# A change to a kernel

A Trainium2 kernel in Tile. Each change is traced through the code before it is run; then its result is given, and at the end why.

## The inputs

From the reference program:

~~~python
D_MODEL = 1024
BATCH = 1
SEQ = 2048
DEPTH = 1
D_PLE = 256
A_HEADS = 4
A_DK = 128
A_DV = 128
A_WIDTH = A_HEADS * A_DK
B_HEADS = 8
B_DH = 64
B_WIDTH = B_HEADS * B_DH
D_MIX = A_WIDTH + B_WIDTH
IN_WIDTHS = (A_WIDTH, A_WIDTH, A_HEADS * A_DV, A_HEADS * A_DV,
             B_WIDTH, B_WIDTH, B_WIDTH, B_WIDTH)
D_IN = sum(IN_WIDTHS)
CHUNK = 64
Q_BLOCK = 128
EPS = 1e-6
kernel_name = "hymba_hgrn2_stickbreaking_trunk"
_first_inputs = setup_inputs
_narrow_inputs = setup_inputs
_drawn_inputs = setup_inputs
def setup_inputs(seed: int = 0) -> dict:
    key = jax.random.key(seed)
    ks = jax.random.split(key, 14)
    f32 = jnp.float32
    nrm = lambda k, shape, s: jax.random.normal(k, shape, f32) * s
    return {
        "x": nrm(ks[0], (BATCH, SEQ, D_MODEL), 1.0),
        "p": nrm(ks[1], (DEPTH, BATCH, SEQ, D_PLE), 1.0),
        "norm_mix": 1.0 + nrm(ks[2], (DEPTH, D_MODEL), 0.02),
        "w_in": nrm(ks[3], (DEPTH, D_MODEL, D_IN), D_MODEL ** -0.5),
        "a_out_norm": 1.0 + nrm(ks[4], (DEPTH, A_HEADS * A_DV), 0.02),
        "b_out_norm": 1.0 + nrm(ks[5], (DEPTH, B_WIDTH), 0.02),
        "w_out": nrm(ks[6], (DEPTH, D_MIX, D_MODEL), 0.5 * D_MIX ** -0.5),
        "lb_logits": nrm(ks[7], (DEPTH, A_WIDTH), 0.1),
        "ple_gate_norm": 1.0 + nrm(ks[8], (DEPTH, D_MODEL), 0.02),
        "w_ple_gate": nrm(ks[9], (DEPTH, D_MODEL, D_MODEL), D_MODEL ** -0.5),
        "w_ple_proj": nrm(ks[10], (DEPTH, D_PLE, D_MODEL), D_PLE ** -0.5),
        "ple_post_norm": 1.0 + nrm(ks[11], (DEPTH, D_MODEL), 0.02),
        "final_norm": 1.0 + nrm(ks[12], (D_MODEL,), 0.02),
    }
def setup_inputs(seed=0):
    import zlib
    import numpy as np
    out = dict(_first_inputs(seed))
    spreads = {}
    factors = {}
    for name, (base, spread) in spreads.items():
        noise = np.random.default_rng([zlib.crc32(name.encode()), seed]).standard_normal(out[name].shape)
        drawn = base * np.exp(spread * noise) if base else spread * noise
        out[name] = __import__('jax').numpy.asarray(drawn.astype(out[name].dtype))
    for name, factor in factors.items():
        out[name] = (out[name] * factor).astype(out[name].dtype)
    return out
def setup_inputs(seed=0):
    out = dict(_narrow_inputs(seed))
    wider = {'norm_mix': 7.94,
     'a_out_norm': 12.0,
     'b_out_norm': 12.0,
     'ple_gate_norm': 12.0,
     'ple_post_norm': 6.91,
     'final_norm': 3.25}
    for name, times in wider.items():
        mean = out[name].mean()
        out[name] = (mean + times * (out[name] - mean)).astype(out[name].dtype)
    return out
def setup_inputs(seed=0):
    import zlib
    import numpy as np
    out = dict(_drawn_inputs(seed))
    spreads = {}
    factors = {}
    for name, (base, spread) in spreads.items():
        noise = np.random.default_rng([zlib.crc32(name.encode()), seed]).standard_normal(out[name].shape)
        drawn = base * np.exp(spread * noise) if base else spread * noise
        out[name] = __import__('jax').numpy.asarray(drawn.astype(out[name].dtype))
    for name, factor in factors.items():
        out[name] = (out[name] * factor).astype(out[name].dtype)
    return out
~~~

## The kernel

This version passes the check below.

~~~python
from contextlib import ExitStack
import concourse.bass as bass
import concourse.tile as tile
from concourse import mybir
from concourse.masks import make_identity
from concourse._compat import with_exitstack
F32 = mybir.dt.float32
F16 = mybir.dt.float16
I32 = mybir.dt.int32
I16 = mybir.dt.int16
AF = mybir.ActivationFunctionType
ALU = mybir.AluOpType
PSUM = bass.MemoryType.PSUM
DRAM = bass.MemoryType.DRAM
P = 128
D = 1024
KD = D // P
CH = 512
EPS = 1e-6
NLEV = 7
WIN = 3
WB = 320
SX, SW, SY, SQ, SK, SV, SKB, SQF, SS, SA, SH, SP = 6, 4, 1, 1, 1, 2, 8, 2, 0, 10, 0, 1
def p2(e):
    return float(2.0 ** e)
@with_exitstack
def trunk_kernel(
    ctx: ExitStack,
    tc: tile.TileContext,
    x_nat, x_t, p_t, w_in, w_out, w_gate, w_ple,
    g_mix, g_y, g_gate, lb_l, g_post, g_fin,
    out,
):
    nc = tc.nc
    S = x_nat.shape[0]
    NB = S // P
    NC = S // CH
    CB = CH // P
    W1 = WB + 1
    AX = mybir.AxisListType.X
    cst = ctx.enter_context(tc.tile_pool(name="cst", bufs=1))
    xpool = ctx.enter_context(tc.tile_pool(name="xpool", bufs=1))
    wpool = ctx.enter_context(tc.tile_pool(name="wpool", bufs=2))
    kv = ctx.enter_context(tc.tile_pool(name="kv", bufs=1))
    wk = ctx.enter_context(tc.tile_pool(name="wk", bufs=1))
    dram = ctx.enter_context(tc.tile_pool(name="dram", bufs=1, space=DRAM))
    ps_pj = ctx.enter_context(tc.tile_pool(name="ps_pj", bufs=3, space=PSUM))
    ps_a = ctx.enter_context(tc.tile_pool(name="ps_a", bufs=3, space=PSUM))
    ps_o = ctx.enter_context(tc.tile_pool(name="ps_o", bufs=1, space=PSUM))
    ps_t = ctx.enter_context(tc.tile_pool(name="ps_t", bufs=1, space=PSUM))
    BUFS = dict(jk=1, kq=2, fa=2, e0=2, e1=2, gs=3, qs0=2, qs1=2, kn=1, sc=2, y=2, kp0=1, kp1=1, qh=2, ql=2, qch=2, qcl=2,
                vh=2, vl=2,  wt=2, at=2, raw=5)
    def f32(tag, shape=(P, CH)):
        return wk.tile(list(shape), F32, name=tag + "_t", tag=tag, bufs=BUFS[tag])
    def f16(tag, shape=(P, CH)):
        return wk.tile(list(shape), F16, name=tag + "_t", tag=tag, bufs=BUFS[tag])
    def raw(name, shape=(P, CH)):
        return f32("raw", shape)
    def pa(name, shape=(P, CH)):
        return ps_a.tile(list(shape), F32, name=name, tag="a")
    def split(hi, lo, src, scale):
        nc.scalar.activation(hi, src, AF.Copy, scale=scale)
        nc.vector.scalar_tensor_tensor(lo, src, scale, hi, op0=ALU.mult, op1=ALU.subtract)
    def rsqrt(ss, n, scale, eps, post=1.0):
        v = wk.tile([P, n], F32, name="rs_v", tag=f"rs_v{n}", bufs=2)
        y = wk.tile([P, n], F32, name="rs_y", tag=f"rs_y{n}", bufs=4)
        nc.vector.tensor_scalar(v, ss, scale / post ** 2, eps / post ** 2, op0=ALU.mult, op1=ALU.add)
        nc.gpsimd.tensor_tensor(y, v, mhalf[:, 0:n], op=ALU.pow)
        return y
    def small(name, n, bufs=4):
        return wk.tile([P, n], F32, name=name, tag=name, bufs=bufs)
    ident = cst.tile([P, P], F32, name="ident")
    make_identity(nc, ident)
    ones = cst.tile([P, P], F32, name="ones")
    nc.gpsimd.memset(ones, p2(SX))
    ones16 = cst.tile([P, P], F16, name="ones16")
    nc.gpsimd.memset(ones16, p2(SQF + SKB - (SQF + 4)))
    mhalf = cst.tile([P, 8], F32, name="mhalf")
    nc.gpsimd.memset(mhalf, -0.5)
    warm = ps_t.tile([P, P], F32, name="warm", tag="t")
    for _ in range(14):
        nc.tensor.matmul(warm, ones, ones, start=True, stop=True)
    gm = cst.tile([P, KD], F32, name="gm")
    gy = cst.tile([P, KD], F32, name="gy")
    gg = cst.tile([P, KD], F32, name="gg")
    lb = cst.tile([P, 4], F32, name="lb")
    oml = cst.tile([P, 4], F32, name="oml")
    flag = cst.tile([P, 2], F32, name="flag")
    nc.gpsimd.memset(flag, 0.0)
    nc.scalar.activation(oml[:, 0:2], flag, AF.Sigmoid)
    dt_ = lambda name, shape, dt=F16: dram.tile(shape, dt, name=name)
    y_d = dt_("y_d", [S, D], F32)
    qh_d, ql_d = dt_("qh_d", [4, P, S]), dt_("ql_d", [4, P, S])
    kh_d, kl_d = dt_("kh_d", [4, P, S]), dt_("kl_d", [4, P, S])
    vh_d, vl_d = dt_("vh_d", [4, P, NB, P]), dt_("vl_d", [4, P, NB, P])
    gs_d = dt_("gs_d", [4, P, S], F32)
    class Weights:
        def __init__(self, src, gain, pool, tags):
            self.src, self.gain = src, gain
            self.h = pool.tile([P, KD, CH], F16, name="wh", tag=tags[0])
            self.l = pool.tile([P, KD, CH], F16, name="wl", tag=tags[1])
            self.r = {}
        def load(self, k, tag="raw"):
            self.r[k] = f32(tag)
            nc.sync.dma_start(self.r[k], self.src[:, k, :])
        def split(self, k):
            g = self.gain[:, k : k + 1]
            nc.scalar.activation(self.h[:, k, :], self.r[k], AF.Copy, scale=g)
            nc.vector.scalar_tensor_tensor(self.l[:, k, :], self.r[k], g, self.h[:, k, :], op0=ALU.mult, op1=ALU.subtract)
        def prepare(self, ks):
            for k in ks:
                self.load(k)
                self.split(k)
    groups = []
    for i in range(4):
        groups += [("B", i), ("A", i)]
    LAST = groups[7][1] + (4 if groups[7][0] == "B" else 0)
    order = [(g, c) for g in range(8) for c in reversed(range(NC))]
    ws = {}
    def w_new(n):
        if n < 9:
            ws[n] = Weights(w_in[n], gm, wpool, ("wh", "wl")) if n < 8 else Weights(w_out[0], gy, wpool, ("wh", "wl"))
        else:
            src, gain = {9: (w_out[1], gy), 10: (w_gate[0], gg), 11: (w_gate[1], gg)}[n]
            c = NC - 1 - (n - 9)
            tags = (f"xh{c}", f"xl{c}") if c >= 1 else (f"xe{n}h", f"xe{n}l")
            ws[n] = Weights(src, gain, xpool, tags)
    clock = [0.0]
    def mm(out_, lhsT, rhs, start, stop):
        nc.tensor.matmul(out_, lhsT, rhs, start=start, stop=stop)
        clock[0] += rhs.free_size() / 2400.0 + 0.003
    def mm3(out_, pairs):
        for n, (x_, y_) in enumerate(pairs):
            mm(out_, x_, y_, n == 0, n == len(pairs) - 1)
    def tr(out_, in_):
        nc.tensor.transpose(out_, in_, ident)
        clock[0] += 0.109
    class Task:
        def __init__(self, gen, after, early):
            self.gen, self.ready, self.unit = gen, clock[0] + after, unit[0] - early
    tasks = []
    unit = [0]
    def spawn(gen, after=0.0, early=0):
        tasks.append(Task(gen, after, early))
    def step_tasks(last):
        for t in tasks:
            if t.ready <= clock[0] and t.unit <= last:
                now, unit[0] = unit[0], t.unit
                try:
                    t.ready = clock[0] + next(t.gen)
                    t.ready = max(t.ready, clock[0])
                except StopIteration:
                    tasks.remove(t)
                unit[0] = now
                return True
        return False
    def run(stream, last):
        for _ in stream:
            while step_tasks(last):
                pass
    def drain(last):
        while [t for t in tasks if t.unit <= last]:
            if not step_tasks(last):
                clock[0] = min(t.ready for t in tasks if t.unit <= last)
    xh, xl = {}, {}
    hss = [slice(0, CH), slice(CH, D)]
    XR = (1.0 / D * p2(-2 * SX), EPS * p2(-2 * SX))
    def x_rows(c, b, hf):
        return x_nat[c * CH + b * P : c * CH + (b + 1) * P, hss[hf]]
    def x_tiles(c):
        xh[c] = xpool.tile([P, KD, CH], F16, name="xh", tag=f"xh{c}")
        xl[c] = xpool.tile([P, KD, CH], F16, name="xl", tag=f"xl{c}")
    def x_turn(c, b, hn, ln):
        for dst, src in ((xh[c], hn), (xl[c], ln)):
            nc.sync.dma_start(dst[:, :, b * P : (b + 1) * P], src, transpose=True)
    def prep_x(c):
        ss = small("ssx", CB, 2)
        hs_ = small("ssx2", 2 * CB, 2)
        for b in range(CB):
            for hf in range(2):
                xn = raw("xn")
                nc.sync.dma_start(xn, x_rows(c, b, hf))
                nc.scalar.activation(xn, xn, AF.Square, accum_out=hs_[:, 2 * b + hf : 2 * b + hf + 1])
            yield 1.0
        xt = {}
        def load_t(k):
            if k < KD and k % 2 == 0:
                pair = f32("kq", (P, 2, CH))
                nc.sync.dma_start(pair, x_t[c, :, k : k + 2, :])
                xt[k], xt[k + 1] = pair[:, 0, :], pair[:, 1, :]
        for k in range(4):
            load_t(k)
        nc.vector.tensor_reduce(ss, hs_.rearrange("p (b h) -> p b h", h=2), axis=AX, op=ALU.add)
        r = rsqrt(ss, CB, 1.0 / D, EPS)
        for b in range(CB):
            dg = wk.tile([P, P], F32, name="dg", tag="dg", bufs=2)
            nc.vector.tensor_scalar(dg, ident, r[:, b : b + 1], None, op0=ALU.mult)
            if b == 0:
                yield 3.0
                bc = pa("bc")
            nc.tensor.matmul(bc[:, b * P : (b + 1) * P], ones, dg, start=True, stop=True)
        bcs = f32("sc")
        nc.scalar.copy(bcs, bc)
        x_tiles(c)
        for k in range(KD):
            load_t(k + 4)
            xs = f32("y")
            nc.vector.tensor_tensor(xs, xt[k], bcs, op=ALU.mult)
            nc.scalar.copy(xh[c][:, k, :], xs)
            (nc.gpsimd if k % 2 else nc.vector).tensor_tensor(xl[c][:, k, :], xs, xh[c][:, k, :], op=ALU.subtract)
            yield 1.2
    def prep_first(c):
        w = ws[0]
        xs = {}
        first = f32("kq", (P, 2, CH))
        def x_load(b):
            for hf in range(2):
                xs[b, hf] = first[:, hf, :] if b == 0 else f32(("gs", "e0", "e1")[b - 1])
                nc.sync.dma_start(xs[b, hf], x_rows(c, b, hf))
        x_load(0)
        nc.sync.dma_start(gm, g_mix)
        nc.gpsimd.tensor_scalar(gm, gm, p2(SW), None, op0=ALU.mult)
        for k in range(KD):
            w.load(k, ("raw", "raw", "raw", "raw", "raw", "y", "y", "sc")[k])
            if k == 3:
                x_load(1)
        x_load(2)
        x_load(3)
        x_tiles(c)
        for b in range(CB):
            hs_ = small("ssx1", 2, 4)
            s_ = small("ss1", 1)
            for hf in range(2):
                junk = f16("wt", (P, CH))
                acc = hs_[:, hf : hf + 1]
                nc.scalar.activation(junk, xs[b, hf], AF.Square, accum_out=acc)
            nc.vector.tensor_tensor(s_, hs_[:, 0:1], hs_[:, 1:2], op=ALU.add)
            r = rsqrt(s_, 1, *XR)
            if b < 3:
                dg = wk.tile([P, P], F32, name="dg", tag="dg", bufs=2)
                nc.vector.tensor_scalar(dg, ident, r, None, op0=ALU.mult)
                for hf in range(2):
                    ps = pa("xt", (P, CB, P))
                    for j in range(CB):
                        nc.tensor.matmul(ps[:, j, :], xs[b, hf][:, j * P : (j + 1) * P], dg, start=True, stop=True)
                    ks = slice(CB * hf, CB * hf + CB)
                    split(xh[c][:, ks, b * P : (b + 1) * P], xl[c][:, ks, b * P : (b + 1) * P], ps, 1.0)
            else:
                hn, ln = f16("kq", (P, D)), f16("fa", (P, D))
                for hf in range(2):
                    split(hn[:, hss[hf]], ln[:, hss[hf]], xs[b, hf], r)
                x_turn(c, b, hn, ln)
            if b == 0:
                for k in range(KD):
                    w.split(k)
                for t, src in ((lb, lb_l), (gy, g_y), (gg, g_gate)):
                    nc.sync.dma_start(t, src)
                    if t is not lb:
                        nc.gpsimd.tensor_scalar(t, t, p2(SW), None, op0=ALU.mult)
    w_new(0)
    prep_first(NC - 1)
    sm = cst.tile([P, 4], F32, name="sm")
    tot = cst.tile([P, 4], F32, name="tot")
    nc.vector.tensor_tensor(sm, lb, lb, op=ALU.subtract)
    nc.scalar.activation(tot, sm, AF.Sigmoid, scale=-1.0)
    nc.scalar.activation(sm, sm, AF.Sigmoid)
    nc.vector.reciprocal(tot, tot)
    nc.vector.tensor_tensor(sm, sm, tot, op=ALU.mult)
    nc.vector.reciprocal(tot, sm)
    nc.vector.tensor_tensor(sm, sm, tot, op=ALU.mult)
    nc.vector.tensor_tensor(oml, sm, sm, op=ALU.subtract)
    nc.vector.tensor_scalar(oml, oml, -1.0, 1.0, op0=ALU.mult, op1=ALU.add)
    masks = cst.tile([P, NLEV, 64], F16, name="masks")
    nc.gpsimd.memset(masks, 1.0)
    for lv in range(NLEV):
        B = 1 << lv
        nb = 64 // B
        m = masks[:, lv, :] if nb == 1 else masks[:, lv, :].rearrange("p (n b) -> p n b", b=B)
        pat = lambda v: [[0, B]] if nb == 1 else [[v, nb], [0, B]]
        nc.gpsimd.affine_select(m, m, pat(-2 * B), ALU.is_ge, 0.0, base=-B, channel_multiplier=1)
        nc.gpsimd.affine_select(m, m, pat(2 * B), ALU.is_ge, 0.0, base=2 * B - 1, channel_multiplier=-1)
    reset = cst.tile([P, 2, W1], F16, name="reset")
    nc.gpsimd.memset(reset, 0.0)
    for hd in range(2):
        nc.vector.tensor_scalar(reset[:, hd, 1 : P + 1], ident, p2(SA), None, op0=ALU.mult)
    UN = p2(-SX - SW)
    def passes(w, c):
        for k in range(KD):
            for a, b in ((w.h, xh[c]), (w.h, xl[c]), (w.l, xh[c])):
                yield k, a, b
    def proj_t(w, c, cols, res, cuts=1):
        pss = [ps_pj.tile([P, CH], F32, name="pj", tag="pj") for _ in cols]
        for i in range(cuts):
            sl = slice(i * CH // cuts, (i + 1) * CH // cuts)
            for n, (k, a, b) in enumerate(passes(w, c)):
                for ps, col in zip(pss, cols):
                    mm(ps[:, sl], a[:, k, col : col + P], b[:, k, sl], n == 0, n == 3 * KD - 1)
                if n % 3 == 2:
                    yield
        res.extend(pss)
    def proj_n(w, c, half, res):
        ps = ps_pj.tile([P, 2, 256], F32, name="pj", tag="pj")
        for i in range(2):
            b0 = (half * 2 + i) * P
            for n, (k, a, b) in enumerate(passes(w, c)):
                mm(ps[:, i, :], b[:, k, b0 : b0 + P], a[:, k, 256:512], n == 0, n == 3 * KD - 1)
                if n % 6 == 5:
                    yield
        res.append(ps)
    def y_out(y, eg, c):
        dst = y_d[c * CH : (c + 1) * CH, eg * P : (eg + 1) * P]
        nc.sync.dma_start(dst.rearrange("(b p) e -> p b e", p=P), y)
    def gate_silu(gs, ps, half):
        sg = gs[:, 2 * half : 2 * half + 2, :]
        nc.scalar.activation(sg, ps[:, :, P:256], AF.Sigmoid, scale=UN)
        nc.vector.scalar_tensor_tensor(sg, ps[:, :, P:256], UN, sg, op0=ALU.mult, op1=ALU.mult)
    pending = {}
    kvt = {}
    def two_tiles(u, w, c, use):
        if u == 0:
            res = []
            yield from proj_t(w, c, [0, P], res, CB)
            for i in range(2):
                use(i, res[i])
        else:
            for i in range(2):
                res = []
                yield from proj_t(w, c, [i * P], res)
                use(i, res[0])
    def proj_A(u, g, h, c):
        w = ws[g]
        kq, f_ = f32("kq", (P, 2, CH)), f32("fa")
        k_, q_ = kq[:, 0, :], kq[:, 1, :]
        def use(i, ps):
            if i == 0:
                nc.scalar.activation(k_, ps, AF.Sigmoid, scale=-UN)
                nc.vector.tensor_scalar(k_, k_, oml[:, h : h + 1], None, op0=ALU.mult)
                nc.vector.tensor_scalar(f_, k_, -1.0, 1.0, op0=ALU.mult, op1=ALU.add)
            else:
                nc.scalar.activation(q_, ps, AF.Sigmoid, scale=UN)
                nc.vector.scalar_tensor_tensor(q_, ps, UN, q_, op0=ALU.mult, op1=ALU.mult)
        yield from two_tiles(u, w, c, use)
        vh, vl = f16("vh", (P, CB, P)), f16("vl", (P, CB, P))
        gs = f32("gs", (P, CB, P))
        for half in range(2):
            res = []
            yield from proj_n(w, c, half, res)
            s2 = slice(2 * half, 2 * half + 2)
            split(vh[:, s2, :], vl[:, s2, :], res[0][:, :, 0:P], UN * p2(SV))
            gate_silu(gs, res[0], half)
        spawn(mix_A(h, c, kq, f_, vh, vl, gs))
    def proj_B(u, g, pr, c):
        w = ws[g]
        if c == NC - 1:
            t = [kv.tile([P, KD * CH], F16, name="bkv", tag=f"bkv{i}") for i in range(3)]
            kvt["kk"] = [t[i][:, 0 : 6 * CH].rearrange("p (h s) -> p h s", h=2) for i in range(2)]
            kvt["v2"] = [t[i][:, 6 * CH :].rearrange("p (b d) -> p b d", d=P) for i in range(2)]
            kvt["v"] = [t[2][:, i * S : (i + 1) * S].rearrange("p (b d) -> p b d", d=P) for i in range(2)]
        kt = dict(kvt)
        cs = slice(c * CH, (c + 1) * CH)
        qh, ql = f16("qh"), f16("ql")
        qs = [f16(f"qs{i}") for i in range(2)]
        lo, hi = slice(0, 64), slice(64, 128)
        def use(i, ps):
            if i == 0:
                split(qh, ql, ps, UN * p2(SQ))
                for dst, src in ((qs[0][lo], qh[lo]), (qs[0][hi], ql[lo]), (qs[1][lo], ql[hi]), (qs[1][hi], qh[hi])):
                    nc.sync.dma_start(dst, src)
                nc.sync.dma_start(qh_d[pr, :, cs], qh)
                nc.sync.dma_start(ql_d[pr, :, cs], ql)
            else:
                kn = f16("kn"), f16("ql")
                split(kn[0], kn[1], ps, UN * p2(SK))
                for src, kk in zip(kn, kt["kk"]):
                    for hd, rr in enumerate((lo, hi)):
                        for part in (lo, hi):
                            nc.sync.dma_start(kk[part, hd, c % 3 * CH : (c % 3 + 1) * CH], src[rr])
                for dst, src in zip((kh_d, kl_d), kn):
                    nc.sync.dma_start(dst[pr, :, cs], src)
        yield from two_tiles(u, w, c, use)
        gs = f32("gs", (P, CB, P))
        for half in range(2):
            res = []
            yield from proj_n(w, c, half, res)
            s2 = slice(c * CB + 2 * half, c * CB + 2 * half + 2)
            split(kt["v"][0][:, s2, :], kt["v"][1][:, s2, :], res[0][:, :, 0:P], UN * p2(SV))
            gate_silu(gs, res[0], half)
        bs = slice(c * CB, (c + 1) * CB)
        for v2, v in zip(kt["v2"], kt["v"]):
            for part in (lo, hi):
                nc.sync.dma_start(v2[part, c % 2 * CB : (c % 2 + 1) * CB, :], v[lo, bs, :])
        nc.sync.dma_start(gs_d[pr, :, cs], gs.rearrange("p b d -> p (b d)"))
        if c == 0:
            nc.sync.dma_start(vh_d[pr], kt["v"][0])
            nc.sync.dma_start(vl_d[pr], kt["v"][1])
        spawn(mix_B(pr, c, qs, kt, gs))
    state = {}
    def mix_A(h, c, kq, f_, vh, vl, gs):
        k_, q_ = kq[:, 0, :], kq[:, 1, :]
        kqf = kq.rearrange("p i t -> p (i t)")
        sc = f32("sc", (P, CB, P))
        pr_ = sc.rearrange("p b t -> p (b t)")
        kp2_ = [f16(f"kp{i}", (P, 2, CH)) for i in range(2)]
        kp = [(t[:, 0, :], t[:, 1, :]) for t in kp2_]
        nc.gpsimd.memset(kp2_[0], 0.0)
        nc.gpsimd.tensor_tensor(pr_, q_, k_, op=ALU.mult)
        split(kp[1][0], kp[1][1], k_, p2(SKB))
        nc.vector.tensor_tensor(q_, q_, f_, op=ALU.mult)
        v4 = lambda t, B: t.rearrange("p (n h b) -> p n h b", h=2, b=B)
        q3 = lambda t, B: t.rearrange("p (n b) -> p n b", b=B)
        T = {0: f_}
        qc = {}
        def parts(lv):
            B = 1 << lv
            qc[lv] = f16("qch", (P, CH // 2)), f16("qcl", (P, CH // 2))
            split(q3(qc[lv][0], B), q3(qc[lv][1], B), v4(q_, B)[:, :, 0, :], p2(SQF))
            if lv > 0:
                kh, kl = kp[(lv + 1) % 2]
                split(v4(kh, B)[:, :, 1, :], v4(kl, B)[:, :, 1, :], v4(k_, B)[:, :, 1, :], p2(SKB))
        def update(lv):
            B = 1 << lv
            nb = CH // (2 * B)
            T2 = T[lv].rearrange("p (n h) -> p n h", h=2)
            act = kqf[:, B : 2 * CH - B].rearrange("p (i m b) -> p i m b", i=2, b=B)[:, :, ::2, :]
            other = T[lv].rearrange("p (n h) -> p h n", h=2).unsqueeze(3).broadcast_to([P, 2, nb, B])
            nc.vector.tensor_tensor(act, act, other, op=ALU.mult)
            T[lv + 1] = wk.tile([P, nb], F32, name="Tn", tag=f"T{lv}")
            nc.vector.tensor_tensor(T[lv + 1], T2[:, :, 0], T2[:, :, 1], op=ALU.mult)
        parts(0)
        update(0)
        prh, prl = f16("qh"), f16("ql")
        split(prh, prl, pr_, p2((SQF + 4)))
        nc.gpsimd.memset(sc, 0.0)
        yield 2.0
        for lv in range(NLEV):
            B = 1 << lv
            kh, kl = kp[(lv + 1) % 2]
            qch, qcl = qc.pop(lv)
            lps = pa("lps", (P, CB, 64))
            for b in range(CB):
                r_ = slice(b * P, (b + 1) * P)
                s2 = slice(b * 64, (b + 1) * 64)
                mm3(lps[:, b, :], [(kh[:, r_], qch[:, s2]), (kh[:, r_], qcl[:, s2]), (kl[:, r_], qch[:, s2])])
            if lv == 4:
                dps = pa("dps", (P, CB, P))
                mm3(dps, [(ones16, prh), (ones16, prl)])
                nc.vector.copy_predicated(sc, ident.bitcast(I32).unsqueeze(1).broadcast_to([P, CB, P]), dps)
            dst = sc.rearrange("p c (n h b) -> p c n h b", h=2, b=B)[:, :, :, 0, :]
            msk = masks[:, lv, :].bitcast(I16)
            if lv == 0:
                nc.vector.copy_predicated(dst[:, :, :, 0], msk.unsqueeze(1).broadcast_to([P, CB, 64]), lps)
            elif B == 64:
                nc.vector.copy_predicated(dst[:, :, 0, :], msk.unsqueeze(1).broadcast_to([P, CB, 64]), lps)
            else:
                m4 = q3(msk, B).unsqueeze(1).broadcast_to([P, CB, 64 // B, B])
                nc.vector.copy_predicated(dst, m4, lps.rearrange("p c (n b) -> p c n b", b=B))
            if lv + 1 < NLEV:
                parts(lv + 1)
                update(lv + 1)
            yield 2.4
        qh, ql = f16("qh"), f16("ql")
        split(qh, ql, q_, p2(SQF))
        scs = f16("wt", (P, 2, CB, P))
        sch, scl = scs[:, 0], scs[:, 1]
        split(sch, scl, sc, p2(SS - SQF - SKB))
        split(kp[0][0], kp[0][1], k_, p2(SKB))
        ktt = f16("at", (P, 2, CB, P))
        nc.sync.dma_start(ktt.rearrange("p l b d -> p (l b) d"), kp2_[0].rearrange("p l t -> p (l t)"), transpose=True)
        kth, ktl = ktt[:, 0], ktt[:, 1]
        yield 7.0
        sp = ps_t.tile([P, CB, P], F32, name="sp", tag="t")
        for b in reversed(range(CB)):
            mm3(sp[:, b, :], [(kth[:, b, :], vh[:, b, :]), (kth[:, b, :], vl[:, b, :]), (ktl[:, b, :], vh[:, b, :])])
        op = ps_o.tile([P, CB, P], F32, name="op", tag="o")
        first = c == NC - 1
        if first:
            state[h] = wk.tile([P, P], F32, name="st_")
        st_ = state[h]
        ss = small("ssA", CB)
        for b in reversed(range(CB)):
            r_ = slice(b * P, (b + 1) * P)
            start_ = first and b == CB - 1
            pairs = [(sch[:, b, :], vh[:, b, :]), (sch[:, b, :], vl[:, b, :]), (scl[:, b, :], vh[:, b, :])]
            if start_:
                nc.vector.tensor_copy(st_, sp[:, b, :])
            else:
                sh = wk.tile([P, P], F16, name="sh", bufs=2)
                sl = wk.tile([P, P], F16, name="sl", bufs=2)
                split(sh, sl, st_, p2(SS - SQF - SKB))
                pairs += [(qh[:, r_], sh), (qh[:, r_], sl), (ql[:, r_], sh)]
                nc.vector.scalar_tensor_tensor(st_, st_, T[NLEV][:, b : b + 1], sp[:, b, :], op0=ALU.mult, op1=ALU.add)
                yield 1.2
            mm3(op[:, b, :], pairs)
            junk = f16("jk", (P, P))
            nc.scalar.activation(junk, op[:, b, :], AF.Square, accum_out=ss[:, b : b + 1])
        r = rsqrt(ss, CB, 1.0 / P, EPS * p2(2 * (SS + SV)))
        y = f32("y", (P, CB, P))
        for b in range(CB):
            nc.vector.scalar_tensor_tensor(y[:, b, :], op[:, b, :], r[:, b : b + 1], gs[:, b, :], op0=ALU.mult, op1=ALU.mult)
        yield 5.0
        y_out(y, h, c)
        done(h, c)
    ZS = p2(-SQ - SK) / 8.0
    def mix_B(pr, c, qs, kt, gs):
        op_ = []
        left = [CB]
        def block(b):
            bg = c * CB + b
            w_ = min(WB, S - bg * P)
            n_ = (w_ + P - 1) // P
            r0 = (c % 3 * CB + b) * P
            n0 = min(w_, 3 * CH - r0)
            win = [(0, n0, r0)] + ([(n0, w_, 0)] if n0 < w_ else [])
            s1_ = slice(b * P, (b + 1) * P)
            sg, f = f32("e0", (P, 2, WB)), f32("e1", (P, 2, W1))
            wt = f16("wt", (P, 2, 5 * P))
            if n_ < WIN:
                nc.gpsimd.memset(wt, 0.0)
            nc.gpsimd.memset(f[:, :, 0:1], 0.0)
            zs = [pa("z") for _ in range(2)]
            for hd in range(2):
                z = zs[hd]
                for a0, a1, r in win:
                    for i in (1, 0):
                        mm(z[:, a0:a1], qs[hd][:, s1_], kt["kk"][i][:, hd, r : r + a1 - a0], i == 1, i == 0)
                nc.scalar.activation(f[:, hd, 1 : 1 + w_], z[:, :w_], AF.Sigmoid, scale=-ZS)
                nc.scalar.activation(sg[:, hd, :w_], z[:, :w_], AF.Sigmoid, scale=ZS)
            pr_ = f
            if w_ == WB:
                fl = lambda t: t.rearrange("p h w -> p (h w)")
                nc.vector.tensor_tensor_scan(fl(pr_), fl(f), fl(reset), 0.0, op0=ALU.mult, op1=ALU.max)
            else:
                for hd in range(2):
                    nc.vector.tensor_tensor_scan(
                        pr_[:, hd, : w_ + 1], f[:, hd, : w_ + 1], reset[:, hd, : w_ + 1], 0.0, op0=ALU.mult, op1=ALU.max)
            nc.vector.tensor_tensor(sg[:, :, :w_], sg[:, :, :w_], pr_[:, :, :w_], op=ALU.mult)
            if bg * P + WB < S:
                nc.gpsimd.tensor_tensor(flag, flag, pr_[:, :, WB], op=ALU.add)
            nc.scalar.copy(wt[:, :, :w_], sg[:, :, :w_])
            lw = min(w_, 2 * P)
            nc.gpsimd.tensor_tensor(wt[:, :, 3 * P : 3 * P + lw], sg[:, :, :lw], wt[:, :, :lw], op=ALU.subtract)
            if n_ == WIN:
                nc.gpsimd.tensor_tensor(wt[:, :, WB : 3 * P], sg[:, :, 2 * P :], wt[:, :, 2 * P : WB], op=ALU.subtract)
            at = f16("at", (P, 2, 5, P))
            nc.sync.dma_start(at.rearrange("p h j t -> p (h j) t"), wt.rearrange("p h s -> p (h s)"), transpose=True)
            yield 16.0
            if not op_:
                op_.append(ps_o.tile([P, CB, 2, 64], F32, name="op", tag="o"))
            op = op_[0]
            for hd in range(2):
                cols = slice(64 * hd, 64 * hd + 64)
                ah = at[:, hd]
                pairs = []
                for j in range(min(n_, 2)):
                    vh, vl = (t[:, bg + j, cols] for t in kt["v"])
                    pairs += [(ah[:, j, :], vh), (ah[:, j, :], vl), (ah[:, 3 + j, :], vh)]
                if n_ == WIN:
                    pairs += [(ah[:, 2, :], v2[:, (bg + 2) % (2 * CB), cols]) for v2 in kt["v2"]]
                mm3(op[:, b, hd, :], pairs)
            left[0] -= 1
            if left[0] == 0:
                spawn(finish())
        def finish():
            op = op_[0]
            sqt = f32("sc", (P, CB * 2, 64))
            op8 = op.rearrange("p b h d -> p (b h) d")
            nc.scalar.activation(sqt, op8, AF.Square)
            ss = small("ssB", CB * 2)
            nc.vector.tensor_reduce(ss, sqt, axis=AX, op=ALU.add)
            r = rsqrt(ss, CB * 2, 1.0 / 64, EPS * p2(2 * (SA + SV)))
            gr = gs.rearrange("p b (h d) -> p (b h) d", h=2)
            nc.gpsimd.tensor_tensor(gr, gr, r.unsqueeze(2).broadcast_to([P, CB * 2, 64]), op=ALU.mult)
            y = f32("y", (P, CB, P))
            nc.vector.tensor_tensor(y.rearrange("p b (h d) -> p (b h) d", h=2), op8, gr, op=ALU.mult)
            yield 7.0
            y_out(y, 4 + pr, c)
            done(4 + pr, c)
        for b in reversed(range(CB)):
            spawn(block(b))
            yield 6.0
    def done(eg, c):
        if (eg, c) == (LAST, NC - 1):
            y_load(0)
    yt = {}
    def y_load(n):
        c, b = NC - 1 - n // CB, CB - 1 - n % CB
        rows = slice((c * CB + b) * P, (c * CB + b + 1) * P)
        t = kv.tile([P, KD * CH], F16, name="yn", tag=f"bkv{n % 2}")
        yf = t[:, 0 : 2 * D].bitcast(F32)
        nc.sync.dma_start(yf, y_d[rows, :])
        if n == 0:
            yt["t"] = kv.tile([P, 4, KD, P], F16, name="fy", tag="bkv2")
        yt[n] = [yt["t"][:, n % 2 * 2 + i] for i in range(2)]
        hl = [t[:, (2 + i) * D : (3 + i) * D] for i in range(2)]
        for hs in hss:
            split(hl[0][:, hs], hl[1][:, hs], yf[:, hs], p2(SY))
        for i in range(2):
            nc.sync.dma_start(yt[n][i], hl[i], transpose=True)
    def nat_proj(pool, tag, lh, ll, nk, w, res, cuts=((0, CH),)):
        for half in range(2):
            for c0, c1 in cuts if half else ((0, CH),):
                ps = pool.tile([P, c1 - c0], F32, name="np", tag=tag)
                n = 0
                for k in range(nk):
                    wh_, wl_ = w(half, k)
                    for a, bb in ((lh(k), wh_), (lh(k), wl_), (ll(k), wh_)):
                        mm(ps, a, bb[:, c0:c1], n == 0, n == 3 * nk - 1)
                        n += 1
                    yield
                res.append(ps)
    def row_rsqrt(srcs, scale, eps, post=1.0):
        s2, s_ = small("ss2", 2), small("ss1", 1)
        for half in range(2):
            junk = f16(f"kp{half}", (P, CH))
            nc.scalar.activation(junk, srcs[half], AF.Square, accum_out=s2[:, half : half + 1])
        nc.vector.tensor_tensor(s_, s2[:, 0:1], s2[:, 1:2], op=ALU.add)
        return rsqrt(s_, 1, scale, eps, post)
    def final_out(st, yh, yl, ph, pl, rows):
        xn = []
        for half in range(2):
            xn.append(raw("xn_f"))
            nc.sync.dma_start(xn[half], x_nat[rows, hss[half]])
        ops_ = []
        yield from nat_proj(ps_pj, "pj", yh, yl, KD, lambda half, k: (ws[8 + half].h[:, k, :], ws[8 + half].l[:, k, :]), ops_)
        h = st["h"] = []
        for half in range(2):
            h.append(f32(f"e{half}"))
            nc.vector.scalar_tensor_tensor(h[half], ops_[half], p2(-SY - SW), xn[half], op0=ALU.mult, op1=ALU.add)
        st["rg"] = row_rsqrt(h, 1.0 / D, EPS, post=p2(-SH - SW))
        pps = []
        yield from nat_proj(ps_a, "a", ph, pl, 2, lambda half, k: (wph[:, k, hss[half]], wpl[:, k, hss[half]]), pps)
        rp = row_rsqrt(pps, 1.0 / D, EPS * p2(2 * (SP + SW)))
        pe = f32("kq", (P, 2, CH))
        st["pe"] = [pe[:, half, :] for half in range(2)]
        for half in range(2):
            nc.vector.scalar_tensor_tensor(st["pe"][half], pps[half], rp, gpost[:, hss[half]], op0=ALU.mult, op1=ALU.mult)
    def final_tr(st):
        hn = [f16(t, (P, D)) for t in ("fa", "gs")]
        for half in range(2):
            split(hn[0][:, hss[half]], hn[1][:, hss[half]], st["h"][half], p2(SH))
        st["ht"] = [f16(t, (P, KD, P)) for t in ("at", "wt")]
        for t, h_ in zip(st["ht"], hn):
            nc.sync.dma_start(t, h_, transpose=True)
    def final_gate(st, rows, last=False):
        ht, h, pe = st["ht"], st["h"], st["pe"]
        gps = []
        cuts = ((0, CH - 128), (CH - 128, CH)) if last else ((0, CH),)
        yield from nat_proj(ps_a, "a", lambda k: ht[0][:, k, :], lambda k: ht[1][:, k, :], KD,
                            lambda half, k: (ws[10 + half].h[:, k, :], ws[10 + half].l[:, k, :]), gps, cuts)
        pieces = [(0, 0, CH)] + [(1, c0, c1) for c0, c1 in cuts]
        ss, s_ = small(f"ssg{len(pieces)}", len(pieces), 2), small("ss1", 1)
        gts = [f32("sc") for _ in range(2)]
        for n, (half, c0, c1) in enumerate(pieces):
            cs = slice(c0, c1)
            gt, p_, h_ = gts[half][:, cs], pe[half][:, cs], h[half][:, cs]
            nc.scalar.activation(gt, gps[n], AF.Sigmoid, scale=st["rg"])
            (nc.vector if last else nc.gpsimd).tensor_tensor(p_, gt, p_, op=ALU.mult)
            nc.vector.tensor_tensor(h_, h_, p_, op=ALU.add)
            junk = f16(f"kp{half}", (P, CH))
            nc.scalar.activation(junk[:, cs], h_, AF.Square, accum_out=ss[:, n : n + 1])
        if last:
            nc.vector.tensor_reduce(s_, ss, axis=AX, op=ALU.add)
        else:
            nc.vector.tensor_tensor(s_, ss[:, 0:1], ss[:, 1:2], op=ALU.add)
        rf = rsqrt(s_, 1, 1.0 / D, EPS)
        for half in range(2):
            ot = f32("y")
            if last:
                nc.gpsimd.tensor_tensor(h[half], h[half], gfin[:, hss[half]], op=ALU.mult)
            if last and half:
                nc.scalar.activation(ot, h[half], AF.Copy, scale=rf)
            elif last:
                nc.vector.tensor_scalar(ot, h[half], rf, None, op0=ALU.mult)
            else:
                nc.vector.scalar_tensor_tensor(ot, h[half], rf, gfin[:, hss[half]], op0=ALU.mult, op1=ALU.mult)
            (nc.scalar if last and half else nc.sync).dma_start(out[rows, hss[half]], ot)
    def p_parts(src, w):
        parts = []
        for k in range(2):
            ptr, hi, lo = raw("ptr", (P, w)), f16("qs0", (P, w)), f16("qs1", (P, w))
            nc.sync.dma_start(ptr, src(k))
            split(hi, lo, ptr, p2(SP))
            parts.append((hi, lo))
        return parts
    def prepare_task(n):
        w = ws[n]
        w.load(0)
        w.load(1)
        for k in range(KD):
            if k + 2 < KD:
                w.load(k + 2)
            w.split(k)
            yield 2.0
    late = {}
    def late_weights():
        gw = wpool.tile([P, 2, D], F32, name="gw", tag="wh")
        nc.sync.dma_start(gw[:, 0, :], g_post.broadcast_to([P, D]))
        nc.sync.dma_start(gw[:, 1, :], g_fin.broadcast_to([P, D]))
        wp = wpool.tile([P, 2, 2, D], F16, name="wp", tag="wl")
        for k in range(2):
            for hf in range(2):
                hs = slice(hf * CH, (hf + 1) * CH)
                wpr = raw("wpr")
                nc.sync.dma_start(wpr, w_ple[:, k, hs])
                split(wp[:, 0, k, hs], wp[:, 1, k, hs], wpr, p2(SW))
        return gw[:, 0, :], gw[:, 1, :], wp[:, 0], wp[:, 1]
    def weight_piece(n, ks):
        for k in ks:
            ws[n].load(k)
            yield 2.5
            ws[n].split(k)
    for u, (g, c) in enumerate(order):
        i0 = NC - 1 - c
        if c == NC - 1:
            w_new(g + 1)
        for n in ([c - 1, c - 2] if u == 0 else [c - 2]):
            if g == 0 and n >= 0:
                spawn(prep_x(n), 0.0 if n == c - 1 else 12.0, 1)
        spawn(weight_piece(g + 1, range(KD * i0 // NC, KD * (i0 + 1) // NC)), 3.0, 1)
        kind, i = groups[g]
        unit[0] = u + 1
        run((proj_A if kind == "A" else proj_B)(u, g, i, c), u)
        drain(u - 1)
        if g == 7 and i0 < 3 and c > 0:
            w_new(9 + i0)
            spawn(prepare_task(9 + i0), 0.5, 1)
    for n in range(9, 12):
        if n not in ws:
            w_new(n)
            for _ in prepare_task(n):
                pass
    drain(len(order))
    gpost, gfin, wph, wpl = late_weights()
    prev = None
    for c in reversed(range(NC)):
        pp = p_parts(lambda k: p_t[c, :, k, :], CH)
        for b in reversed(range(CB)):
            sl = slice(b * P, (b + 1) * P)
            rows = slice((c * CB + b) * P, (c * CB + b + 1) * P)
            st = {}
            n = (NC - 1 - c) * CB + CB - 1 - b
            if n + 1 < NB:
                y_load(n + 1)
            yh, yl = yt[n]
            run(final_out(st, lambda k: yh[:, k, :], lambda k: yl[:, k, :],
                          lambda k: pp[k][0][:, sl], lambda k: pp[k][1][:, sl], rows), -1)
            if prev is not None:
                run(final_gate(*prev), -1)
            final_tr(st)
            prev = (st, rows)
    drain(99)
    run(final_gate(*prev, last=True), -1)
    def final_block(yh, yl, ph, pl, rows):
        st = {}
        for _ in final_out(st, yh, yl, ph, pl, rows):
            pass
        final_tr(st)
        for _ in final_gate(st, rows):
            pass
    ind = small("ind", 2, 1)
    nc.vector.tensor_scalar(ind, flag, 0.0, None, op0=ALU.is_gt)
    fps = ps_t.tile([1, 2], F32, name="fps", tag="t")
    nc.tensor.matmul(fps, ones[:, 0:1], ind, start=True, stop=True)
    fsum = small("fsum", 1, 1)
    nc.vector.tensor_reduce(fsum[0:1], fps, axis=AX, op=ALU.add)
    fint = wk.tile([1, 1], I32, name="fint")
    nc.vector.tensor_scalar(fint, fsum[0:1], 0.0, None, op0=ALU.is_gt)
    far = nc.values_load(fint[0:1, 0:1], min_val=0, max_val=1)
    def full_rows(rs, gkv, gyt, cc, bb):
        r0 = cc * CH + bb * P
        rows = bass.ds(r0, P)
        yh, yl = gyt[:, :, 0:P], gyt[:, :, P : 2 * P]
        ya = f32("sc")
        nc.sync.dma_start(ya, y_d[rows, 0 : 4 * P])
        yp = [f16(f"kp{i}") for i in range(2)]
        split(yp[0], yp[1], ya, p2(SY))
        for t, p_ in zip((yh, yl), yp):
            nc.sync.dma_start(t[:, 0:4, :], p_, transpose=True)
        nc.vector.memset(rs, 0.0)
        nc.vector.tensor_copy(rs[:, rows], ident)
        for pr in range(4):
            q = [f16(t, (P, P)) for t in ("vh", "vl")]
            kk = [gkv[0][:, i * S : (i + 1) * S] for i in range(2)]
            vv = [gkv[1][:, i * S : (i + 1) * S].rearrange("p (b c) -> p b c", c=P) for i in range(2)]
            gsb = f32("gs", (P, P))
            for t, src in zip(q, (qh_d, ql_d)):
                nc.sync.dma_start(t, src[pr, :, rows])
            for t, src in zip(kk + vv, (kh_d, kl_d, vh_d, vl_d)):
                nc.sync.dma_start(t, src[pr])
            nc.sync.dma_start(gsb, gs_d[pr, :, rows])
            op = ps_o.tile([P, 2, 64], F32, name="gop", tag="o")
            for hd in range(2):
                rr = slice(64 * hd, 64 * hd + 64)
                carry = None
                for m in range(NC):
                    ms = slice(m * CH, (m + 1) * CH)
                    z = pa("gz")
                    for n, (a, b2_) in enumerate(((q[0], kk[0]), (q[0], kk[1]), (q[1], kk[0]))):
                        nc.tensor.matmul(z, a[rr, :], b2_[rr, ms], start=n == 0, stop=n == 2)
                    f, sg = f32("fa"), f32("kq")
                    nc.scalar.activation(f, z, AF.Sigmoid, scale=-ZS)
                    nc.scalar.activation(sg, z, AF.Sigmoid, scale=ZS)
                    new = f32("e1", (P, CH + 1))
                    if m == 0:
                        nc.vector.memset(new[:, 0:1], 0.0)
                    else:
                        nc.vector.tensor_copy(new[:, 0:1], carry[:, CH : CH + 1])
                    carry = new
                    nc.vector.tensor_tensor_scan(carry[:, 1:], f, rs[:, ms], carry[:, 0:1], op0=ALU.mult, op1=ALU.max)
                    nc.vector.tensor_tensor(sg, sg, carry[:, 0:CH], op=ALU.mult)
                    at = pa("gat", (P, CB, P))
                    for j in range(CB):
                        nc.tensor.transpose(at[:, j, :], sg[:, j * P : (j + 1) * P], ident)
                    ath, atl = f16("kp0", (P, CB, P)), f16("kp1", (P, CB, P))
                    split(ath, atl, at, p2(SA))
                    for j in range(CB):
                        s_ = m * CB + j
                        vs = [v[:, s_, rr] for v in vv]
                        for n, (a, b2_) in enumerate(((ath, vs[0]), (ath, vs[1]), (atl, vs[0]))):
                            nc.tensor.matmul(op[:, hd, :], a[:, j, :], b2_, start=s_ == 0 and n == 0, stop=s_ == NB - 1 and n == 2)
            sq_ = f32("sc", (P, 2, 64))
            nc.scalar.activation(sq_, op, AF.Square)
            ss = small("gss", 2, 1)
            nc.vector.tensor_reduce(ss, sq_, axis=AX, op=ALU.add)
            r = rsqrt(ss, 2, 1.0 / 64, EPS * p2(2 * (SA + SV)))
            y = f32("y", (P, 2, 64))
            for hd in range(2):
                nc.vector.scalar_tensor_tensor(y[:, hd, :], op[:, hd, :], r[:, hd : hd + 1], gsb[:, 64 * hd : 64 * hd + 64],
                                               op0=ALU.mult, op1=ALU.mult)
            tp = ps_t.tile([P, P], F32, name="gtp", tag="t")
            nc.tensor.transpose(tp, y.rearrange("p h d -> p (h d)"), ident)
            split(yh[:, 4 + pr, :], yl[:, 4 + pr, :], tp, p2(SY))
        pp = p_parts(lambda k: p_t[bass.ds(cc, 1), :, k, bass.ds(bb * P, P)].rearrange("o p t -> (o p) t"), P)
        final_block(lambda k: yh[:, k, :], lambda k: yl[:, k, :], lambda k: pp[k][0], lambda k: pp[k][1], rows)
    with tc.If(far > 0):
        rs = xpool.tile([P, S], F32, name="rs", tag="xl0")
        gyt = xpool.tile([P, KD, CH], F16, name="gyt", tag="xh0")
        gkv = [kv.tile([P, KD * CH], F16, name="gkv", tag=f"bkv{i}") for i in range(2)]
        with tc.For_i(0, NC, 1) as cc:
            with tc.For_i(0, CB, 1) as bb:
                full_rows(rs, gkv, gyt, cc, bb)
def lay_out(x, p, norm_mix, w_in, a_out_norm, b_out_norm, w_out, lb_logits,
            ple_gate_norm, w_ple_gate, w_ple_proj, ple_post_norm, final_norm):
    import numpy as np
    c_ = np.ascontiguousarray
    S = x.shape[1]
    xr = x[0][::-1]
    pr = p[0, 0][::-1]
    tt = lambda a: c_(a.reshape(S // CH, CH, -1, P).transpose(0, 3, 2, 1))
    wt = lambda w: c_(w.reshape(-1, P, w.shape[1]).transpose(1, 0, 2))
    col = lambda g: c_(g.reshape(-1, P).T)
    w = w_in[0]
    aq, af, ai, ag, bq, bk, bv, bg = (w[:, i * 512 : (i + 1) * 512] for i in range(8))
    gr = []
    for i in range(4):
        s = slice(i * P, (i + 1) * P)
        for parts in ((bq, bk, bv, bg), (af, aq, ai, ag)):
            gr.append(np.stack([wt(m[:, s]) for m in parts], axis=2).reshape(P, KD, CH))
    hv = lambda w: c_(np.stack([wt(w[:, :CH]), wt(w[:, CH:])]))
    return {
        "x_nat": c_(xr), "x_t": tt(xr), "p_t": tt(pr), "w_in": c_(np.stack(gr)),
        "w_out": hv(w_out[0]), "w_gate": hv(w_ple_gate[0]), "w_ple": wt(w_ple_proj[0]),
        "g_mix": col(norm_mix[0]), "g_y": col(np.concatenate([a_out_norm[0], b_out_norm[0]])),
        "g_gate": col(ple_gate_norm[0]), "lb_l": col(lb_logits[0]),
        "g_post": c_(ple_post_norm[0][None, :]), "g_fin": c_(final_norm[None, :]),
    }
def kernel(**inputs):
    import numpy as np
    import concourse.bacc as bacc
    from concourse.bass_utils import run_bass_kernel_spmd
    arrays = lay_out(**{n: np.asarray(a) for n, a in inputs.items()})
    nc = bacc.Bacc("TRN2", target_bir_lowering=False, num_devices=1)
    args = [nc.dram_tensor(n, a.shape, mybir.dt.from_np(a.dtype), kind="ExternalInput").ap() for n, a in arrays.items()]
    S = arrays["x_nat"].shape[0]
    args.append(nc.dram_tensor("out", (S, D), F32, kind="ExternalOutput").ap())
    with tile.TileContext(nc, schedule_with_timeline_sim=True) as tc:
        trunk_kernel(tc, *args)
    r = run_bass_kernel_spmd(nc, [arrays], core_ids=[0])
    return np.ascontiguousarray(r.results[0]["out"][::-1])[None]
~~~

## The check

Each version is built for the chip and then run in the instruction-level simulator with its race detector on. The run must end, and the outputs must be finite and agree with the reference within bounds. A version can fail by a data race, a semaphore race, a deadlock, NaN or inf, wrong values, a read of memory that it has not written, or a refusal by the build. The simulator fills memory that was never written with NaN and refuses most reads of bytes that still belong to an earlier tile. Tile gives a tile its slot at its first write; tiles of one tag take their slots in the order in which the code first writes them, while other ready work may be reordered; a deadlock over slots is found when the kernel is built.

## Change 1, to the kernel above

~~~diff
--- before.py
+++ after.py
@@ -48,7 +48,7 @@
     ps_a = ctx.enter_context(tc.tile_pool(name="ps_a", bufs=3, space=PSUM))
     ps_o = ctx.enter_context(tc.tile_pool(name="ps_o", bufs=1, space=PSUM))
     ps_t = ctx.enter_context(tc.tile_pool(name="ps_t", bufs=1, space=PSUM))
-    BUFS = dict(jk=1, kq=2, fa=2, e0=2, e1=2, gs=3, qs0=2, qs1=2, kn=1, sc=2, y=2, kp0=1, kp1=1, qh=2, ql=2, qch=2, qcl=2,
+    BUFS = dict(jk=1, kq=2, fa=2, e0=2, e1=2, gs=3, qs0=2, qs1=2, kn=1, sc=2, y=2, kp0=1, kp1=1, qh=2, ql=2,
                 vh=2, vl=2,  wt=2, at=2, raw=5)
     def f32(tag, shape=(P, CH)):
         return wk.tile(list(shape), F32, name=tag + "_t", tag=tag, bufs=BUFS[tag])
@@ -334,11 +334,11 @@
         def use(i, ps):
             if i == 0:
                 nc.scalar.activation(k_, ps, AF.Sigmoid, scale=-UN)
-                nc.vector.tensor_scalar(k_, k_, oml[:, h : h + 1], None, op0=ALU.mult)
-                nc.vector.tensor_scalar(f_, k_, -1.0, 1.0, op0=ALU.mult, op1=ALU.add)
+                nc.vector.tensor_scalar(k_, k_, oml[:, h : h + 1], p2(SKB), op0=ALU.mult, op1=ALU.mult)
+                nc.vector.tensor_scalar(f_, k_, -p2(-SKB), 1.0, op0=ALU.mult, op1=ALU.add)
             else:
                 nc.scalar.activation(q_, ps, AF.Sigmoid, scale=UN)
-                nc.vector.scalar_tensor_tensor(q_, ps, UN, q_, op0=ALU.mult, op1=ALU.mult)
+                nc.vector.scalar_tensor_tensor(q_, ps, UN * p2(SQF), q_, op0=ALU.mult, op1=ALU.mult)
         yield from two_tiles(u, w, c, use)
         vh, vl = f16("vh", (P, CB, P)), f16("vl", (P, CB, P))
         gs = f32("gs", (P, CB, P))
@@ -395,52 +395,49 @@
             nc.sync.dma_start(vl_d[pr], kt["v"][1])
         spawn(mix_B(pr, c, qs, kt, gs))
     state = {}
+    lvt = []
     def mix_A(h, c, kq, f_, vh, vl, gs):
         k_, q_ = kq[:, 0, :], kq[:, 1, :]
         kqf = kq.rearrange("p i t -> p (i t)")
         sc = f32("sc", (P, CB, P))
         pr_ = sc.rearrange("p b t -> p (b t)")
-        kp2_ = [f16(f"kp{i}", (P, 2, CH)) for i in range(2)]
-        kp = [(t[:, 0, :], t[:, 1, :]) for t in kp2_]
-        nc.gpsimd.memset(kp2_[0], 0.0)
+        if not lvt:
+            for i in range(2):
+                lvt.append(f16(f"kp{i}", (P, 2, 2, CH)))
+                nc.gpsimd.memset(lvt[i], 0.0)
         nc.gpsimd.tensor_tensor(pr_, q_, k_, op=ALU.mult)
-        split(kp[1][0], kp[1][1], k_, p2(SKB))
         nc.vector.tensor_tensor(q_, q_, f_, op=ALU.mult)
-        v4 = lambda t, B: t.rearrange("p (n h b) -> p n h b", h=2, b=B)
         q3 = lambda t, B: t.rearrange("p (n b) -> p n b", b=B)
         T = {0: f_}
-        qc = {}
+        def act(t, B):
+            return t[:, B : 2 * CH - B].rearrange("p (i m b) -> p i m b", i=2, b=B)[:, :, ::2, :]
         def parts(lv):
             B = 1 << lv
-            qc[lv] = f16("qch", (P, CH // 2)), f16("qcl", (P, CH // 2))
-            split(q3(qc[lv][0], B), q3(qc[lv][1], B), v4(q_, B)[:, :, 0, :], p2(SQF))
-            if lv > 0:
-                kh, kl = kp[(lv + 1) % 2]
-                split(v4(kh, B)[:, :, 1, :], v4(kl, B)[:, :, 1, :], v4(k_, B)[:, :, 1, :], p2(SKB))
+            hl = [lvt[lv % 2][:, i].rearrange("p i t -> p (i t)") for i in range(2)]
+            nc.scalar.copy(act(hl[0], B), act(kqf, B))
+            nc.vector.tensor_tensor(act(hl[1], B), act(kqf, B), act(hl[0], B), op=ALU.subtract)
         def update(lv):
             B = 1 << lv
             nb = CH // (2 * B)
             T2 = T[lv].rearrange("p (n h) -> p n h", h=2)
-            act = kqf[:, B : 2 * CH - B].rearrange("p (i m b) -> p i m b", i=2, b=B)[:, :, ::2, :]
             other = T[lv].rearrange("p (n h) -> p h n", h=2).unsqueeze(3).broadcast_to([P, 2, nb, B])
-            nc.vector.tensor_tensor(act, act, other, op=ALU.mult)
+            nc.vector.tensor_tensor(act(kqf, B), act(kqf, B), other, op=ALU.mult)
             T[lv + 1] = wk.tile([P, nb], F32, name="Tn", tag=f"T{lv}")
             nc.vector.tensor_tensor(T[lv + 1], T2[:, :, 0], T2[:, :, 1], op=ALU.mult)
         parts(0)
         update(0)
         prh, prl = f16("qh"), f16("ql")
-        split(prh, prl, pr_, p2((SQF + 4)))
+        split(prh, prl, pr_, p2(4 - SKB))
         nc.gpsimd.memset(sc, 0.0)
         yield 2.0
         for lv in range(NLEV):
             B = 1 << lv
-            kh, kl = kp[(lv + 1) % 2]
-            qch, qcl = qc.pop(lv)
+            kh, kl, qh, ql = (lvt[lv % 2][:, i, j, :] for j in range(2) for i in range(2))
+            early = lambda t, r_: t[:, r_].rearrange("p (n h b) -> p n h b", h=2, b=B)[:, :, 0, :]
             lps = pa("lps", (P, CB, 64))
             for b in range(CB):
                 r_ = slice(b * P, (b + 1) * P)
-                s2 = slice(b * 64, (b + 1) * 64)
-                mm3(lps[:, b, :], [(kh[:, r_], qch[:, s2]), (kh[:, r_], qcl[:, s2]), (kl[:, r_], qch[:, s2])])
+                mm3(lps[:, b, :], [(kh[:, r_], early(qh, r_)), (kh[:, r_], early(ql, r_)), (kl[:, r_], early(qh, r_))])
             if lv == 4:
                 dps = pa("dps", (P, CB, P))
                 mm3(dps, [(ones16, prh), (ones16, prl)])
@@ -459,13 +456,14 @@
                 update(lv + 1)
             yield 2.4
         qh, ql = f16("qh"), f16("ql")
-        split(qh, ql, q_, p2(SQF))
+        split(qh, ql, q_, 1.0)
         scs = f16("wt", (P, 2, CB, P))
         sch, scl = scs[:, 0], scs[:, 1]
         split(sch, scl, sc, p2(SS - SQF - SKB))
-        split(kp[0][0], kp[0][1], k_, p2(SKB))
+        kf = f16("wt", (P, 2, CH))
+        split(kf[:, 0], kf[:, 1], k_, 1.0)
         ktt = f16("at", (P, 2, CB, P))
-        nc.sync.dma_start(ktt.rearrange("p l b d -> p (l b) d"), kp2_[0].rearrange("p l t -> p (l t)"), transpose=True)
+        nc.sync.dma_start(ktt.rearrange("p l b d -> p (l b) d"), kf.rearrange("p l t -> p (l t)"), transpose=True)
         kth, ktl = ktt[:, 0], ktt[:, 1]
         yield 7.0
         sp = ps_t.tile([P, CB, P], F32, name="sp", tag="t")
~~~

### Trace

1. The hunks in order.
- `BUFS`: tags `qch` and `qcl` are removed.
- `proj_A.use`: `k_` is scaled by 2^SKB = 2^8, `f_` is formed with `-p2(-SKB)`, and `q_` is scaled by 2^SQF = 2^2.
- `lvt = []` at kernel level: two f16 tiles `(P, 2, 2, CH)` on tags `kp0`, `kp1` (bufs=1), created and zeroed only `if not lvt`. They replace the per-call `kp2_`.
- `act`, `parts`, `update`: one strided copy and one subtract write the k and q hi/lo parts into `lvt[lv % 2]`.
- `split(prh, prl, pr_, p2(4 - SKB))`: new scale.
- Level loop: operands come from `lvt[lv % 2]`, and the moving operand is the strided view `early(...)`; PSUM tag `a` is unchanged.
- Tail: `qh, ql` are split at 1.0; a new tile `kf` on tag `wt` (bufs=2) is the source of the transposing DMA into `ktt` (tag `at`).

2. Scales. `k_` now holds k·2^8, so `f_ = 1 - k_·2^-8 = 1 - k`, as before. `pr_ = q_·k_` holds qk·2^10; times `p2(4 - SKB)` = 2^-4 gives qk·2^6, equal to the old `p2(SQF + 4)` = 2^6. `ones16` = 2^(2+8-6) = 2^4 brings the diagonal to 2^10, which `p2(SS - SQF - SKB)` removes. The final splits at 1.0 give q·2^2 and k·2^8, the old values. The magnitudes that reach f16 are the old ones.

3. Indices of `act`. `kqf` is k in columns 0..511 and q in 512..1023. The slice `B : 1024 - B` has 1024 - 2B columns, so each `i` holds 512 - B columns, `m` = 512/B - 1.
- lv=0, B=1: i=0 starts at 1, blocks 1, 3, ..., 511 (odd k columns); i=1 starts at 512, q columns 0, 2, ..., 510.
- lv=3, B=8: m=63, 32 blocks kept; k columns 8..15, 24..31, ...; q columns 0..7, 16..23, ...
- lv=6, B=64: m=7, 4 blocks; k 64..127, ..., 448..511; q 0..63, ..., 384..447.

`hl[i]` is `lvt[..][:, i]` flattened to 1024 columns, k then q, so the same view lands on the same positions. The generator `for j ... for i ...` yields (i,j) = (0,0), (1,0), (0,1), (1,1): k hi, k lo, q hi, q lo. That matches `kh, kl, qh, ql`.

4. Are unwritten bytes read? `kh[:, r_]` reads all 128 columns of a block, though `parts` writes only the odd B-blocks. `nc.gpsimd.memset(lvt[i], 0.0)` writes both tiles whole before the first `parts(0)`. Stale columns from earlier levels or calls are finite, and they become output partitions of `lps` that the mask drops: column block n keeps partitions 2Bn+B to 2Bn+2B-1, the odd block. `early(qh, r_)` takes h=0, the even blocks that `parts(lv)` has just written, 64 elements, matching `lps[:, b, :]`. The memset and the mask close this.

5. Do two `mix_A` calls share `lvt` at once? Within an A group, `mix_A` of unit u is spawned at its end with `unit` u+1. It runs in `run(..., u+1)` and is only forced to finish by `drain(u + 1)`, at the end of unit u+2. The next `mix_A` has `unit` u+2 and may step during unit u+2. The level phase lasts 2.0 + 7·2.4 = 18.8 clock units. One projection unit issues 48 matmuls of 512 columns (0.216 each) and 96 of 256 (0.110 each), about 20.9, plus the tasks' own matmuls. The levels of one call therefore are traced before the next call begins, by a modest margin. Tile orders the accesses to one tile, so no race arises here.

6. Who else uses `kp0` and `kp1`? `mix_B` does not. The final phase does: `row_rsqrt` has `junk = f16(f"kp{half}", (P, CH))`, and `final_gate` has the same line. These come after `drain(len(order))`, when all 16 `mix_A` calls (4 heads × 4 chunks) are traced. Does the long life of `lvt` block them? `lvt[0]` is last read by level 6 and `lvt[1]` by level 5 of the last call, and neither read depends on a final-phase instruction. The single slot is released after those reads, and the junk tiles then take it. `full_rows` uses the tags later still and never touches `lvt`. No cycle forms on these tags.

7. Space. `kp0` and `kp1` grow from 2·512·2 = 2048 to 4096 bytes each, +4096. `qch` and `qcl` were 256·2 = 512 bytes × 2 bufs × 2 tags, −2048. `kf` is 2048 bytes under the `wt` size 2·640·2 = 2560. Net growth is 2048 bytes per partition, so the total matters. In bytes, before the change:
- xpool 4·2·8192 = 65536; tags for n=9,10,11 have c=3,2,1, so no `xe` tags. wpool 2·2·8192 = 32768. kv 3·8192 = 24576. Sum 122880.
- wk: jk 256, kq 8192, fa 4096, e0 5120, e1 2·2568 = 5136, gs 6144, qs0+qs1 4096, kn 1024, sc 4096, y 4096, kp 4096, qh+ql 4096, qch+qcl 2048, vh+vl 4096, wt 5120, at 5120, raw 10240. Sum 77072. Further: dg 1024, `st_` 512, sh+sl 1024, T0..T6 2032, small tiles about 1800 with padding. About 83500.
- cst: ident 512, ones 512, ones16 256, masks 896, reset 1284, small tiles about 300. About 3800.

The old total is about 210200 and the new one about 212200. The Trainium skill, "SBUF — State Buffer", gives about 208 KiB usable after the descriptor scratch, about 212,800 bytes. About 600 bytes remain if small tiles pad to 32 bytes. At a coarser padding the margin could vanish. On the counted bytes it fits.

8. Slots of `wt`. `scs` and `kf` are both first written in one step, taking both slots. `kf` is released after the transposing DMA, which needs an `at` slot; `scs` lives until the `mm3(op...)` matmuls. At a B→A boundary the last `mix_B` blocks hold `wt` only until their own DMA, and their `at` readers are traced 16 clock units later, by `drain` at the latest, one unit ahead of the next-but-one call. `mix_A` reaches this step over 18.8 units into the unit after, when those blocks are finished. For A→A, the next call's `scs` takes the slot `kf` freed, and its `kf` needs the earlier `scs`, whose readers are traced 7.0 + 4·1.2 units after their write, well before. At A→B a block's `wt` waits for `kf`'s DMA or for the `scs` matmuls; the last `mix_A` runs during unit B0, `mix_B` starts in B1, when that tail is traced or within a few units of it, and `kf`'s slot is free for the first block. No cycle is found.

9. Operand legality. The ScalarE copy and the VectorE subtract use SBUF operands with three free dims, all starting at partition 0. f16 offsets are element aligned. The subtract is out of place. The strided moving operand steps only within a partition, which the skill's SBUF page allows for later dims; at B=1 it is 64 elements at step 2. `mm` calls `rhs.free_size()`, 64. The transposing DMA has an f16 source and the same shapes as before.

10. Weighing. No fault is certain. The riskiest new access is the full-width read of `lvt` as the stationary operand, closed by `nc.gpsimd.memset(lvt[i], 0.0)` and the masks. The possible faults rank: SBUF space at build (margin near 600 bytes), then a slot cycle on `wt`, then interleaved `mix_A` levels. The forecast is that the version passes.

Verdict before the run: it passes the check (chance of passing: 70 in 100).

### Result

The version passed the check. It also gave the right result on a Trainium2 chip.

## Why change 1 passed

A near version read memory that it had not written, or went out of bounds:

~~~text
RuntimeError: Attempt to read data for sbuf tensor kp0_t_2686 (id: 322) accessed memory that's potentially conflicting with
  - kp0_t_2307 (line 56, id: 293)
~~~

From that version to this one:

~~~diff
--- before.py
+++ after.py
@@ -396,5 +396,5 @@
         spawn(mix_B(pr, c, qs, kt, gs))
     state = {}
-    first_A = [True]
+    lvt = []
     def mix_A(h, c, kq, f_, vh, vl, gs):
         k_, q_ = kq[:, 0, :], kq[:, 1, :]
@@ -402,9 +402,8 @@
         sc = f32("sc", (P, CB, P))
         pr_ = sc.rearrange("p b t -> p (b t)")
-        lvt = [f16(f"kp{i}", (P, 2, 2, CH)) for i in range(2)]
-        if first_A:
-            for t in lvt:
-                nc.gpsimd.memset(t, 0.0)
-            first_A.clear()
+        if not lvt:
+            for i in range(2):
+                lvt.append(f16(f"kp{i}", (P, 2, 2, CH)))
+                nc.gpsimd.memset(lvt[i], 0.0)
         nc.gpsimd.tensor_tensor(pr_, q_, k_, op=ALU.mult)
         nc.vector.tensor_tensor(q_, q_, f_, op=ALU.mult)
~~~

The weak place is the stationary operand `kh[:, r_]`, `kl[:, r_]`. Each matmul reads all 128 columns, while `parts(lv)` writes only the odd B-blocks of k, 256 of 512 columns. The simulator's rule, which the message shows, decides the case: it refuses most reads of bytes that still belong to an earlier tile of the slot, this matmul operand's included.

Here `lvt = []` stands outside `mix_A`, and `if not lvt:` creates and zeroes the two tiles once. All 16 calls use the same tile objects, so `nc.gpsimd.memset(lvt[i], 0.0)` has written every byte under the name that is read. Stale columns feed only `lps` partitions that `masks` drops.

The near version also zeroed once (`if first_A:`), but ran `lvt = [f16(f"kp{i}", (P, 2, 2, CH)) for i in range(2)]` in every call. With `kp0=1`, each new tile took the same slot, and only half its k columns had been written when its first level read it. Level 0 reads `lvt[0]`, which fits the tag in the message. `kp0_t_2686` is likely the second call's tile and `kp0_t_2307` the first's. Whether that read harms a chip: not run. The kernel before the change wrote each fresh tile whole per call: `nc.gpsimd.memset(kp2_[0], 0.0)` and `split(kp[1][0], kp[1][1], k_, p2(SKB))`.

The trace in hindsight. Step 4 decided it, with steps 1 and 6 treating `lvt` as one long-lived pair of tiles. Its closing words, "The memset and the mask close this", name too little: the near version had a first-call memset and still failed. The one-time creation under `if not lvt:` is what makes the memset cover later calls.

Step 7 estimated the small tiles and their padding, and steps 5 and 8 rested on clock estimates. The result settles these doubts: the 2048 added bytes fit, the build found no slot cycle on `wt` or `kp0`/`kp1`, and the calls did not spoil each other's levels in `lvt`, in the simulator and on the chip.

To carry over. When a per-call memset becomes a one-time memset of a buffer that is later written in part but read whole, check that the tile itself is created once and reused. A fresh tile on the same tag does not inherit the earlier tile's bytes, and the simulator refuses most reads of them.
